# Conditioning phase: the sums of squares for the first norm move into the modulation-weight loop, with one arrival semaphore per chunk of x

A Trainium2 kernel in raw Bass, reviewed for correctness before it was run.

## The reference

~~~python
import jax, jax.numpy as jnp
from jax import lax
import numpy as np
D_MODEL = 1024
BATCH = 1
SEQ = 1024
DEPTH = 1
DEC_BATCH = 8
DEC_SEQ = 8
PAST_LEN = 8192
PAGE_SIZE = 128
CONV_DIM = D_MODEL // 2
CONV_W = 3
GLA_HEADS = 4
GLA_DK = D_MODEL // 2
GLA_DV = D_MODEL
GLA_HEAD_K = GLA_DK // GLA_HEADS
GLA_HEAD_V = GLA_DV // GLA_HEADS
GLA_GATE_RANK = 16
GLA_GATE_TAU = 16.0
GLA_CHUNK = 16
PEER_HEADS = 8
PEER_NKEYS = 128
PEER_EXPERTS = PEER_NKEYS * PEER_NKEYS
PEER_QDIM = 256
PEER_HALF = PEER_QDIM // 2
PEER_TOPK = 16
PEER_BLOCK = 128
N_MOD = 6
EPS = 1e-6
IN_SIZES = (CONV_DIM, CONV_DIM, CONV_DIM, GLA_DK, GLA_DK, GLA_DV, GLA_DV, D_MODEL, D_MODEL, GLA_GATE_RANK)
W_IN_COLS = sum(IN_SIZES)
kernel_name = "hybrid_conv_gla_peer_decoder_step"
def rms_norm(x, w):
    x32 = x.astype(jnp.float32)
    y = x32 * lax.rsqrt(jnp.mean(x32 * x32, axis=-1, keepdims=True) + EPS)
    return (y * w.astype(jnp.float32)).astype(x.dtype)
def short_conv(u, buf, w, bias):
    t = u.shape[1]
    full = jnp.concatenate([buf.astype(u.dtype), u], axis=1)
    y = bias + w[CONV_W - 1] * full[:, CONV_W - 1:CONV_W - 1 + t]
    for i in range(CONV_W - 1):
        y = y + w[i] * full[:, i:i + t]
    return y, full[:, t:].astype(buf.dtype)
def gla_chunked(q, k, v, log_a, s0):
    b, t, h, _ = q.shape
    dv = v.shape[-1]
    n_chunks = -(-t // GLA_CHUNK)
    pad = n_chunks * GLA_CHUNK - t
    def prep(a):
        a = jnp.pad(a.astype(jnp.float32), ((0, 0), (0, pad), (0, 0), (0, 0)))
        return a.reshape(b, n_chunks, GLA_CHUNK, h, a.shape[-1]).transpose(1, 0, 3, 2, 4)
    qc, kc, vc, gc = prep(q), prep(k), prep(v), prep(log_a)
    causal = jnp.tril(jnp.ones((GLA_CHUNK, GLA_CHUNK), dtype=bool))[None, None, :, :, None]
    def step(s, inp):
        qi, ki, vi, gi = inp
        cum = jnp.cumsum(gi, axis=2)
        o_inter = jnp.einsum('bhcd,bhde->bhce', qi * jnp.exp(cum), s)
        rel = cum[:, :, :, None, :] - cum[:, :, None, :, :]
        decay = jnp.exp(jnp.where(causal, rel, -jnp.inf))
        scores = jnp.einsum('bhid,bhjd,bhijd->bhij', qi, ki, decay)
        o = o_inter + jnp.einsum('bhij,bhje->bhie', scores, vi)
        last = cum[:, :, -1:, :]
        s_new = jnp.exp(last[:, :, 0, :])[..., None] * s + jnp.einsum('bhjd,bhje->bhde', ki * jnp.exp(last - cum), vi)
        return s_new, o
    s_fin, o = lax.scan(step, s0.astype(jnp.float32), (qc, kc, vc, gc))
    o = o.transpose(1, 0, 3, 2, 4).reshape(b, n_chunks * GLA_CHUNK, h, dv)[:, :t]
    return o, s_fin
def mixer(h, conv_buf, gla_state, w_in, conv_w, conv_b, w_alpha, b_alpha, gla_norm_w, w_proj_a, w_proj_b, w_out):
    bsz, t, _ = h.shape
    points = [int(p) for p in np.cumsum(IN_SIZES)[:-1]]
    bg, cg, hin, q, k, v, r, ga, gb, alow = jnp.split(h @ w_in, points, axis=-1)
    y_conv, new_buf = short_conv(cg * hin, conv_buf, conv_w, conv_b)
    branch_a = (bg * y_conv) @ w_proj_a
    log_a = jax.nn.log_sigmoid((alow @ w_alpha + b_alpha).astype(jnp.float32)) / GLA_GATE_TAU
    qh = q.reshape(bsz, t, GLA_HEADS, GLA_HEAD_K) * (GLA_HEAD_K ** -0.5)
    kh = k.reshape(bsz, t, GLA_HEADS, GLA_HEAD_K)
    vh = v.reshape(bsz, t, GLA_HEADS, GLA_HEAD_V)
    ah = log_a.reshape(bsz, t, GLA_HEADS, GLA_HEAD_K)
    o, s_new = gla_chunked(qh, kh, vh, ah, gla_state)
    o = rms_norm(o.astype(h.dtype), gla_norm_w.reshape(GLA_HEADS, GLA_HEAD_V))
    o = o.reshape(bsz, t, GLA_DV) * jax.nn.silu(r)
    branch_b = o @ w_proj_b
    merged = jax.nn.sigmoid(ga) * branch_a + jax.nn.sigmoid(gb) * branch_b
    return merged @ w_out, new_buf, s_new.astype(gla_state.dtype)
def peer(h, wq, subkeys, u_tab, v_tab):
    b, t, d = h.shape
    n = b * t
    nb = -(-n // PEER_BLOCK)
    tokens = jnp.pad(h.reshape(n, d), ((0, nb * PEER_BLOCK - n), (0, 0))).reshape(nb, PEER_BLOCK, d)
    def block(xb):
        q = (xb @ wq).reshape(PEER_BLOCK, PEER_HEADS, 2, PEER_HALF)
        s = jnp.einsum('thpd,hpkd->thpk', q, subkeys)
        sv, si = lax.top_k(s, PEER_TOPK)
        cand = (sv[:, :, 0, :, None] + sv[:, :, 1, None, :]).reshape(PEER_BLOCK, PEER_HEADS, PEER_TOPK * PEER_TOPK)
        cand_id = (si[:, :, 0, :, None] * PEER_NKEYS + si[:, :, 1, None, :]).reshape(PEER_BLOCK, PEER_HEADS, PEER_TOPK * PEER_TOPK)
        top_v, top_i = lax.top_k(cand, PEER_TOPK)
        expert = jnp.take_along_axis(cand_id, top_i, axis=-1)
        gate = jax.nn.softmax(top_v.astype(jnp.float32), axis=-1).astype(xb.dtype)
        act = jax.nn.gelu(jnp.einsum('thkd,td->thk', u_tab[expert], xb))
        return jnp.einsum('thk,thkd->td', gate * act, v_tab[expert])
    out = lax.map(block, tokens)
    return out.reshape(nb * PEER_BLOCK, d)[:n].reshape(b, t, d)
def decoder_layer(x, c, conv_buf, gla_state, params):
    (n_mix_pre, n_mix_post, n_ffn_pre, n_ffn_post, w_ada, b_ada, w_in, conv_w, conv_b,
     w_alpha, b_alpha, gla_norm_w, w_proj_a, w_proj_b, w_out, peer_wq, peer_subkeys, peer_u, peer_v) = params
    mod = (jax.nn.silu(c) @ w_ada + b_ada)[:, None, :]
    sh1, sc1, g1, sh2, sc2, g2 = jnp.split(mod, N_MOD, axis=-1)
    h = rms_norm(x, n_mix_pre) * (1.0 + sc1) + sh1
    m, new_buf, new_state = mixer(h, conv_buf, gla_state, w_in, conv_w, conv_b, w_alpha, b_alpha,
                                  gla_norm_w, w_proj_a, w_proj_b, w_out)
    x = x + g1 * rms_norm(m, n_mix_post)
    h = rms_norm(x, n_ffn_pre) * (1.0 + sc2) + sh2
    x = x + g2 * rms_norm(peer(h, peer_wq, peer_subkeys, peer_u, peer_v), n_ffn_post)
    return x, new_buf, new_state
def setup_inputs(seed: int = 0) -> dict:
    key = jax.random.key(seed)
    ks = jax.random.split(key, 26)
    def nrm(k, shape, scale):
        return jax.random.normal(k, shape, jnp.float32) * scale
    def gain(k, width):
        return 1.0 + nrm(k, (DEPTH, width), 0.05)
    return {
        'x_prompt': nrm(ks[0], (BATCH, SEQ, D_MODEL), 1.0),
        'x_sample': nrm(ks[1], (DEC_BATCH, DEC_SEQ, D_MODEL), 1.0),
        'c_prompt': nrm(ks[2], (BATCH, D_MODEL), 1.0),
        'c_sample': nrm(ks[3], (DEC_BATCH, D_MODEL), 1.0),
        'state_conv': nrm(ks[4], (DEPTH, DEC_BATCH, CONV_W - 1, CONV_DIM), 1.0),
        'state_gla': nrm(ks[5], (DEPTH, DEC_BATCH, GLA_HEADS, GLA_HEAD_K, GLA_HEAD_V), 1.0),
        'norm_mix_pre': gain(ks[6], D_MODEL),
        'norm_mix_post': gain(ks[7], D_MODEL),
        'norm_ffn_pre': gain(ks[8], D_MODEL),
        'norm_ffn_post': gain(ks[9], D_MODEL),
        'w_ada': nrm(ks[10], (DEPTH, D_MODEL, N_MOD * D_MODEL), 0.5 * D_MODEL ** -0.5),
        'b_ada': nrm(ks[11], (DEPTH, N_MOD * D_MODEL), 0.02),
        'w_in': nrm(ks[12], (DEPTH, D_MODEL, W_IN_COLS), D_MODEL ** -0.5),
        'conv_w': nrm(ks[13], (DEPTH, CONV_W, CONV_DIM), CONV_W ** -0.5),
        'conv_b': nrm(ks[14], (DEPTH, CONV_DIM), 0.02),
        'w_alpha': nrm(ks[15], (DEPTH, GLA_GATE_RANK, GLA_DK), GLA_GATE_RANK ** -0.5),
        'b_alpha': nrm(ks[16], (DEPTH, GLA_DK), 0.1),
        'gla_norm_w': gain(ks[17], GLA_DV),
        'w_proj_a': nrm(ks[18], (DEPTH, CONV_DIM, D_MODEL), CONV_DIM ** -0.5),
        'w_proj_b': nrm(ks[19], (DEPTH, GLA_DV, D_MODEL), GLA_DV ** -0.5),
        'w_out': nrm(ks[20], (DEPTH, D_MODEL, D_MODEL), D_MODEL ** -0.5),
        'peer_wq': nrm(ks[21], (DEPTH, D_MODEL, PEER_HEADS * PEER_QDIM), D_MODEL ** -0.5),
        'peer_subkeys': nrm(ks[22], (DEPTH, PEER_HEADS, 2, PEER_NKEYS, PEER_HALF), PEER_HALF ** -0.5),
        'peer_u': nrm(ks[23], (DEPTH, PEER_EXPERTS, D_MODEL), D_MODEL ** -0.5),
        'peer_v': nrm(ks[24], (DEPTH, PEER_EXPERTS, D_MODEL), PEER_HEADS ** -0.5),
    }
def reference(x_prompt, x_sample, c_prompt, c_sample, state_conv, state_gla,
              norm_mix_pre, norm_mix_post, norm_ffn_pre, norm_ffn_post, w_ada, b_ada,
              w_in, conv_w, conv_b, w_alpha, b_alpha, gla_norm_w, w_proj_a, w_proj_b, w_out,
              peer_wq, peer_subkeys, peer_u, peer_v):
    yp, ys = x_prompt, x_sample
    conv_p, gla_p, conv_s, gla_s = [], [], [], []
    n_prompt = x_prompt.shape[0]
    for l in range(DEPTH):
        params = (norm_mix_pre[l], norm_mix_post[l], norm_ffn_pre[l], norm_ffn_post[l], w_ada[l], b_ada[l],
                  w_in[l], conv_w[l], conv_b[l], w_alpha[l], b_alpha[l], gla_norm_w[l],
                  w_proj_a[l], w_proj_b[l], w_out[l], peer_wq[l], peer_subkeys[l], peer_u[l], peer_v[l])
        buf0 = jnp.zeros((n_prompt, CONV_W - 1, CONV_DIM), state_conv.dtype)
        s0 = jnp.zeros((n_prompt, GLA_HEADS, GLA_HEAD_K, GLA_HEAD_V), state_gla.dtype)
        yp, bp, sp = decoder_layer(yp, c_prompt, buf0, s0, params)
        ys, bs, ss = decoder_layer(ys, c_sample, state_conv[l], state_gla[l], params)
        conv_p.append(bp)
        gla_p.append(sp)
        conv_s.append(bs)
        gla_s.append(ss)
    return (yp, ys, jnp.stack(conv_p), jnp.stack(gla_p), jnp.stack(conv_s), jnp.stack(gla_s))
_drawn_inputs = setup_inputs
def setup_inputs(seed=0):
    import zlib
    import numpy as np
    out = dict(_drawn_inputs(seed))
    spreads = {}
    factors = {'norm_ffn_post': 3.907, 'conv_b': 2.772}
    for name, (base, spread) in spreads.items():
        noise = np.random.default_rng([zlib.crc32(name.encode()), seed]).standard_normal(out[name].shape)
        drawn = base * np.exp(spread * noise) if base else spread * noise
        out[name] = __import__('jax').numpy.asarray(drawn.astype(out[name].dtype))
    for name, factor in factors.items():
        out[name] = (out[name] * factor).astype(out[name].dtype)
    return out
~~~

## The kernel before

This version passed the check below.

Parts that the change does not touch are left out, as marked.

~~~python
import numpy as np
import concourse.bass as bass
from concourse import mybir
from concourse.alu_op_type import AluOpType as ALU
from contextlib import ExitStack
F32 = mybir.dt.float32
F32R = mybir.dt.float32r
BF16 = mybir.dt.bfloat16
U32 = mybir.dt.uint32
ACT = mybir.ActivationFunctionType
AX = mybir.AxisListType
P = 128
D = 1024
KD = D // P
SEQ = 1024
NSEQ, LSEQ = 8, 8
T = SEQ + NSEQ * LSEQ
NC = 1 + NSEQ
NT = -(-T // P)
TAIL = T - (NT - 1) * P
NST = NT - 1 + NSEQ
TB = [(0, 384), (384, 384), (768, 320)]
CC = D // 2 // P
CW = 3
H, DK, DV = 4, 128, 256
RANK = 16
TAU = 16.0
LV = 7
PH, NK, TOPK = 8, 128, 16
HK = PH * TOPK
GB = 64
NGB = T // GB
CP = 4
NSTEP = NK // CP
PICK_CHUNKS = 3
GATE_CHUNKS = 6
EPS = 1e-6
LOWEST = -3.0e38
class Steps:
    def __init__(self, eng, sem, base=0):
        self.eng, self.sem, self.base, self.n = eng, sem, base, 0
    def __call__(self, ins, passed=None):
        self.n += 1
        ins.then_inc(self.sem, 1)
        self.eng.wait_ge(self.sem, self.base + self.n)
        if passed is not None:
            self.eng.sem_inc(passed, 1)
def rows(t):
    return P if t < NT - 1 else TAIL
def per_sequence(ap):
    return ap[:, :, None].broadcast_to([P, NSEQ, LSEQ])
def chunk_masks():
    sums = np.zeros((2, LV + 2, P, P), np.float32)
    pairs = np.zeros((2, LV + 1, P, P), np.float32)
    j, i = np.arange(P)[:, None], np.arange(P)[None, :]
    for kind, (n, size) in enumerate([(P, P), (TAIL, LSEQ)]):
        ok = (j < n) & (i < n)
        for l in range(LV):
            half = 1 << l
            if 2 * half > size:
                continue
            mid = i // (2 * half) * (2 * half) + half
            sums[kind, l] = ok & (((i >= mid) & (j >= mid) & (j <= i)) | ((i < mid) & (j > i) & (j < mid)))
            pairs[kind, l] = ok & (i // (2 * half) == j // (2 * half)) & (i >= mid) & (j < mid)
        start = i // size * size
        sums[kind, LV] = ok & (j >= start) & (j <= i)
        sums[kind, LV + 1] = ok & (j > i) & (j < start + size)
        pairs[kind, LV] = ok & (i == j)
    return sums.transpose(2, 0, 1, 3).copy(), pairs.transpose(2, 0, 1, 3).copy()
class Scope:
    def __init__(self, nc, name):
        self.nc, self.name, self.tensors, self.engines, self.sems = nc, name, ExitStack(), ExitStack(), []
    def __enter__(self):
        return self
    def __exit__(self, *a):
        self.engines.close()
        if self.sems:
            self.nc.clear_and_free_semaphores(self.sems)
            self.nc.all_engine_barrier()
        self.tensors.close()
    def sb(self, name, shape, dt=F32):
        return self.tensors.enter_context(self.nc.sbuf_tensor(f"{self.name}_{name}", shape, dt))
    def ps(self, name, shape):
        return self.tensors.enter_context(self.nc.psum_tensor(f"{self.name}_{name}", shape, F32))
    def sem(self, name):
        self.sems.append(self.nc.alloc_semaphore(f"{self.name}_{name}"))
        return self.sems[-1]
    def block(self):
        return self.engines.enter_context(self.nc.Block())
def project3(nc, banks, w_hi, w_lo, rhs_hi, rhs_lo, nk):
    for bank, (t0, n) in zip(banks, TB):
        for k in range(nk):
            hi, lo = rhs_hi[:, k, t0:t0 + n], rhs_lo[:, k, t0:t0 + n]
            nc.tensor.matmul(bank[:, 0:n], w_hi[:, k, :], hi, start=(k == 0), stop=False)
            nc.tensor.matmul(bank[:, 0:n], w_hi[:, k, :], lo, start=False, stop=False)
            last = nc.tensor.matmul(bank[:, 0:n], w_lo[:, k, :], hi, start=False, stop=(k == nk - 1))
        yield last
def split(nc, pool, hi, lo, raw, high, low, count):
    nc.gpsimd.tensor_copy(hi, raw).then_inc(high, 1)
    pool.wait_ge(high, count)
    nc.gpsimd.tensor_tensor(lo, raw, hi.bitcast(F32), ALU.subtract).then_inc(low, 1)
def norm_squares(nc, act, s, src, sq, ready=None):
    for k in range(KD):
        if ready is not None:
            act.wait_ge(ready, k + 1)
        if k >= 2:
            act.wait_ge(s["summed"], k - 1)
        nc.scalar.activation(sq[:, k % 2, :], src[:, k, :], ACT.Square).then_inc(s["squared"], 1)
def norm_sums(nc, pe, s, ones, sq, banks):
    for k in range(KD):
        pe.wait_ge(s["squared"], k + 1)
        for bank, (t0, n) in zip(banks, TB):
            last = nc.tensor.matmul(bank[:, 0:n], ones[:, :], sq[:, k % 2, t0:t0 + n],
                                    start=(k == 0), stop=(k == KD - 1))
        last.then_inc(s["summed"], 1)
def norm_roots(nc, act, s, banks, root, eps, width=D, base=0):
    for bank, (t0, n) in zip(banks, TB):
        nc.scalar.activation(root[:, t0:t0 + n], bank[:, 0:n], ACT.Ln, bias=eps[:, 0:1],
                             scale=1.0 / width).then_inc(s["logged"], 1)
    act.wait_ge(s["logged"], base + len(TB))
    nc.scalar.activation(root[:, :], root[:, :], ACT.Exp, scale=-0.5).then_inc(s["rooted"], 1)
def norm_sems(sc, tag=""):
    return {n: sc.sem(tag + n) for n in ("squared", "summed", "logged", "rooted")}
def modulate(nc, step, out, src, rstd, tmp, gain, shift, done):
    for k in range(KD):
        if k >= 1:
            step.eng.wait_ge(done, k)
        step(nc.vector.tensor_tensor(tmp[:, :], src[:, k, :], rstd[:, :], ALU.mult))
        nc.vector.tensor_scalar(out[:, k, 0:SEQ], tmp[:, 0:SEQ], gain[:, k, 0:1], shift[:, k, 0:1],
                                ALU.mult, ALU.add)
        tail = tmp[:, SEQ:T].rearrange("p (s t) -> p s t", s=NSEQ)
        otail = out[:, k, SEQ:T].rearrange("p (s t) -> p s t", s=NSEQ)
        step(nc.vector.tensor_tensor(tail, tail, per_sequence(gain[:, k, 1:NC]), ALU.mult))
        nc.vector.tensor_tensor(otail, tail, per_sequence(shift[:, k, 1:NC]), ALU.add).then_inc(done, 1)
def residual(nc, step, x, m, rstd, tmp, gain, done):
    for k in range(KD):
        if k >= 1:
            step.eng.wait_ge(done, k)
        step(nc.vector.tensor_tensor(tmp[:, :], m[:, k, :], rstd[:, :], ALU.mult))
        tail = tmp[:, SEQ:T].rearrange("p (s t) -> p s t", s=NSEQ)
        step(nc.vector.tensor_tensor(tail, tail, per_sequence(gain[:, k, 1:NC]), ALU.mult))
        step(nc.vector.scalar_tensor_tensor(out=x[:, k, 0:SEQ], in0=tmp[:, 0:SEQ], scalar=gain[:, k, 0:1],
                                            in1=x[:, k, 0:SEQ], op0=ALU.mult, op1=ALU.add))
        nc.vector.tensor_tensor(x[:, k, SEQ:T], x[:, k, SEQ:T], tmp[:, SEQ:T], ALU.add).then_inc(done, 1)
def condition_phase(nc, A, G):
    with Scope(nc, "cond") as sc:
        WN = 512
        NL = 6 * D // WN
        NBUF = 3
        h_hi, h_lo = G["h_hi"], G["h_lo"]
        x = sc.sb("x", [P, KD, T])
        w = sc.sb("w", [P, NBUF, KD, WN])
        c = sc.sb("c", [P, KD, NC])
        sc_c = sc.sb("silu_c", [P, KD, NC])
        rows_mod = sc.sb("rows_mod", [NC, 2, WN])
        mod = sc.sb("mod", [P, 6 * KD, NC])
        bias = sc.sb("bias", [P, 6 * KD])
        gains = sc.sb("gains", [P, 4, KD])
        sq = sc.sb("sq", [P, 2, T])
        root = sc.sb("root", [P, T])
        tmp = sc.sb("tmp", [P, T])
        small_in, x_in, w_in = sc.sem("small_in"), sc.sem("x_in"), [sc.sem(f"w_in{b}") for b in range(NBUF)]
        sig, silu, w_used, r_out, t_mm, mod_out, own, ready, done, high, low = (sc.sem(n) for n in (
            "sig silu w_used r_out t_mm mod_out own ready done high low").split())
        ns = norm_sems(sc)
        PS = G["PS"]
        block = sc.block()
        NF = WN // P
        @block.sync
        def _(sp):
            for dst, src in ((c, A["cond"]), (bias, A["ada_bias"]), (gains, A["gains"])):
                sp.dma_start(dst[:], src).then_inc(small_in, 16)
            for n in range(NL):
                if n >= NBUF:
                    sp.wait_ge(w_used, n - NBUF + 1)
                sp.dma_start(w[:, n % NBUF], A["w_ada"][n]).then_inc(w_in[n % NBUF], 16)
                if n < KD:
                    sp.dma_start(x[:, n, :], A["x"][n]).then_inc(x_in, 16)
        @block.gpsimd
        def _(pool):
            nc.gpsimd.memset(G["ones"][:, :], 1.0).then_inc(ready, 1)
            nc.gpsimd.memset(G["eps"][:, :], EPS).then_inc(ready, 1)
            nc.gpsimd.memset(G["one"][:, :], 1.0).then_inc(ready, 1)
            nc.gpsimd.memset(G["ident"][:, :], 0.0).then_inc(ready, 1)
            pool.wait_ge(ready, 4)
            nc.gpsimd.affine_select(out=G["ident"][:, :], in_=G["ident"][:, :], compare_op=ALU.not_equal,
                                    fill=1.0, base=0, pattern=[[-1, P]], channel_multiplier=1).then_inc(ready, 1)
            nc.gpsimd.iota(G["iota"][:, :], [[1, P]], base=0, channel_multiplier=0,
                           allow_small_or_imprecise_dtypes=True).then_inc(ready, 1)
            for k in range(KD):
                pool.wait_ge(high, k + 1)
                nc.gpsimd.tensor_tensor(h_lo[:, k, :], x[:, k, :], h_hi[:, k, :].bitcast(F32), ALU.subtract)
        @block.scalar
        def _(act):
            act.wait_ge(small_in, 48)
            nc.scalar.activation(sc_c[:], c[:], ACT.Sigmoid).then_inc(sig, 1)
            for n in range(NL):
                act.wait_ge(w_used, n + 1)
                if n >= 2:
                    act.wait_ge(t_mm, n - 1)
                nc.scalar.activation(rows_mod[:, n % 2, :], PS[0:NC, n % 2, 0:WN], ACT.Copy).then_inc(r_out, 1)
            act.wait_ge(x_in, 16 * KD)
            norm_squares(nc, act, ns, x, sq)
            act.wait_ge(ready, 6)
            act.wait_ge(ns["summed"], KD)
            norm_roots(nc, act, ns, [PS[:, b] for b in (4, 5, 6)], root, G["eps"])
            for k in range(KD):
                act.wait_ge(done, k + 1)
                nc.scalar.activation(h_hi[:, k, :], x[:, k, :], ACT.Copy).then_inc(high, 1)
        @block.tensor
        def _(pe):
            pe.wait_ge(ready, 6)
            pe.wait_ge(silu, 1)
            def transposes(n):
                pe.wait_ge(r_out, n + 1)
                if n >= 2:
                    pe.wait_ge(mod_out, n - 1)
                for f in range(NF):
                    last = nc.tensor.transpose(PS[:, 2 + n % 2, f * NC:(f + 1) * NC],
                                               rows_mod[:, n % 2, f * P:(f + 1) * P], G["ident"][0:NC, 0:NC])
                last.then_inc(t_mm, 1)
            for n in range(NL):
                pe.wait_ge(w_in[n % NBUF], 16 * (n // NBUF) + 16)
                if n >= 2:
                    pe.wait_ge(r_out, n - 1)
                for k in range(KD):
                    last = nc.tensor.matmul(PS[0:NC, n % 2, 0:WN], sc_c[:, k, :], w[:, n % NBUF, k, :],
                                            start=(k == 0), stop=(k == KD - 1))
                last.then_inc(w_used, 1)
                if n:
                    transposes(n - 1)
            transposes(NL - 1)
            norm_sums(nc, pe, ns, G["ones"], sq, [PS[:, b] for b in (4, 5, 6)])
        @block.vector
        def _(dve):
            step = Steps(dve, own)
            dve.wait_ge(sig, 1)
            nc.vector.tensor_tensor(sc_c[:], sc_c[:], c[:], ALU.mult).then_inc(silu, 1)
            dve.wait_ge(small_in, 48)
            for n in range(NL):
                dve.wait_ge(t_mm, n + 1)
                nc.vector.tensor_tensor(mod[:, n * NF:(n + 1) * NF, :],
                                        PS[:, 2 + n % 2, 0:NF * NC].rearrange("p (b c) -> p b c", c=NC),
                                        bias[:, n * NF:(n + 1) * NF][:, :, None].broadcast_to([P, NF, NC]),
                                        ALU.add).then_inc(mod_out, 1)
            dve.wait_ge(mod_out, NL)
            for n, (shift, scale, gate) in enumerate(((0, 1, 2), (3, 4, 5))):
                seg = lambda q: mod[:, q * KD:(q + 1) * KD, :]
                g = lambda q: gains[:, q, :][:, :, None].broadcast_to([P, KD, NC])
                step(nc.vector.scalar_tensor_tensor(out=G["gain"][:, n], in0=seg(scale), scalar=1.0, in1=g(2 * n),
                                                    op0=ALU.add, op1=ALU.mult))
                step(nc.vector.tensor_tensor(G["gate"][:, n], seg(gate), g(2 * n + 1), ALU.mult))
                step(nc.vector.tensor_copy(G["shift"][:, n], seg(shift)))
            dve.wait_ge(ns["rooted"], 1)
            modulate(nc, step, x, x, root, tmp, G["gain"][:, 0], G["shift"][:, 0], done)
def heads_phase(nc, A, G):
    with Scope(nc, "gla") as sc:
        NW = 6
        NSLOT = 4
        SLOT = (0, 1, 2, 3, 0, 1)
        h_hi, h_lo, PS = G["h_hi"], G["h_lo"], G["PS"]
        w = sc.sb("w", [P, 2, KD, P])
        w_hi, w_lo = sc.sb("w_hi", [P, NSLOT, KD, P], F32R), sc.sb("w_lo", [P, NSLOT, KD, P], F32R)
        lw_hi, lw_lo = sc.sb("lw_hi", [P, KD, RANK], F32R), sc.sb("lw_lo", [P, KD, RANK], F32R)
        low = sc.sb("low", [RANK + 1, NT * P])
        w_alpha = sc.sb("w_alpha", [RANK + 1, H * DK])
        gnorm = sc.sb("gnorm", [P, 2 * H])
        q, k = sc.sb("q", [P, T]), sc.sb("k", [P, T])
        v = sc.sb("v", [P, NT, DV])
        g_hi, g_lo = sc.sb("g_hi", [P, NT, DK], F32R), sc.sb("g_lo", [P, NT, DK], F32R)
        soft = sc.sb("soft", [P, NT, DK])
        w_low = soft[:, 0, :].rearrange("p (k r) -> p k r", k=KD)
        r = sc.sb("r", [P, 2, T])
        o = sc.sb("o", [P, 2, T])
        E = sc.sb("E", [P, 2, LV + 2, P])
        Qc = sc.sb("Qc", [P, 3, P])
        decayed = sc.sb("decayed", [P, 4])
        least = r[:].rearrange("p e t -> p (e t)")[:, 0:NT * DK].rearrange("p (t d) -> p t d", d=DK)
        sT = sc.sb("sT", [P, P])
        kT = sc.sb("kT", [P, P])
        seq_rows = sc.sb("seq_rows", [TAIL, NSEQ])
        S = sc.sb("S", [P, DV])
        Ss = sc.sb("Ss", [P, NSEQ, DV])
        odd = Ss[:].rearrange("p s e -> p (s e)").rearrange("p (n l i) -> p n l i", n=2, i=P)
        Q2 = (sc.sb("Q", [P, LV, P]), odd[:, 0, 0:LV])
        K2 = (sc.sb("K", [P, LV + 1, P]), odd[:, 1, 0:LV + 1])
        sums, pairs = sc.sb("sums", [P, LV + 2, P], F32R), sc.sb("pairs", [P, LV + 1, P])
        sums_s, pairs_s = sc.sb("sums_s", [TAIL, LV + 2, TAIL], F32R), sc.sb("pairs_s", [TAIL, LV + 1, TAIL])
        SUMS, PAIRS = (sums, sums_s), (pairs, pairs_s)
        prod = soft[:, 0:LV + 1, :]
        kTs = E[0:TAIL, 1, 0:NSEQ, :]
        sg = v[:].rearrange("p t e -> p (t e)")[:, 0:2 * T].rearrange("p (e t) -> p e t", e=2)
        flat = soft[:].rearrange("p t d -> p (t d)")[:, 0:T]
        names = ("small_in low_in low_ready low_mm q_mm k_mm q_out k_out z_mm z_min z_abs g_ready v_mm v_out r_mm r_out r_sig "
                 "e_mm e_exp qk s_mm s_red t_mm t_out o_mm o_out st_mm st_out kts st_in st_saved st_free "
                 "sq_ready sums own act_own scaled normed o_free ob_saved high low_part passed lw_high lw_low "
                 "logged rooted masked masks_set g_high").split()
        M = {n: sc.sem(n) for n in names}
        w_in = [sc.sem(f"w_in{b}") for b in range(2)]
        block = sc.block()
        bank = lambda b: PS[:, b]
        tiles = [(t, rows(t), 0 if t < NT - 1 else 1) for t in range(NT)]
        assert NT % 2
        @block.sync
        def _(sp):
            sp.sem_inc(M["st_free"], 1)
            sp.sem_inc(M["o_free"], 1)
            sp.dma_start(w_low, A["w_low"]).then_inc(M["low_in"], 16)
            def bring(i, b):
                sp.dma_start(w[:, b % 2], A["w_heads"][i, b]).then_inc(w_in[b % 2], 16)
            for b in range(2):
                bring(0, b)
            for dst, src in ((w_alpha, A["w_alpha"]), (gnorm, A["gla_norm"]),
                             (seq_rows, A["seq_rows"]), (E[:, 0], A["mask_sums"][:, 0]), (pairs, A["mask_pairs"][:, 0]),
                             (E[0:TAIL, 1, :, 0:TAIL], A["mask_sums"][0:TAIL, 1, :, 0:TAIL]),
                             (pairs_s, A["mask_pairs"][0:TAIL, 1, :, 0:TAIL])):
                sp.dma_start(dst[:], src).then_inc(M["small_in"], 16)
            for b in range(2, NW):
                sp.wait_ge(M["low_part"], b - 1)
                bring(0, b)
            def states(i):
                sp.wait_ge(M["s_mm"], NT * i + NT - 1)
                sp.dma_start(Ss[:], A["state"][i]).then_inc(M["st_in"], 16)
            def put(i):
                sp.wait_ge(M["st_out"], NST * (i + 1))
                sp.dma_start(A["out_gla_p"][i], S[:]).then_inc(M["st_saved"], 16)
                sp.dma_start(A["out_gla_s"][i], Ss[:]).then_inc(M["st_saved"], 16)
                sp.wait_ge(M["st_saved"], 32 * (i + 1))
                sp.sem_inc(M["st_free"], 1)
                sp.wait_ge(M["normed"], 2 * (i + 1))
                sp.dma_start(A["ob"][i], o[:]).then_inc(M["ob_saved"], 16)
            with sp.Fori(1, H) as i:
                for b in range(4):
                    sp.wait_ge(M["low_part"], NW * i + b - 1)
                    bring(i, b)
                states(i - 1)
                put(i - 1)
                for b in range(4, NW):
                    sp.wait_ge(M["low_part"], NW * i + b - 1)
                    bring(i, b)
                sp.wait_ge(M["ob_saved"], 16 * i)
                sp.sem_inc(M["o_free"], 1)
            states(H - 1)
            put(H - 1)
            sp.wait_ge(M["ob_saved"], 16 * H)
        @block.gpsimd
        def _(pool):
            pool.wait_ge(M["low_in"], 16)
            split(nc, pool, lw_hi[:], lw_lo[:], w_low[:], M["lw_high"], M["lw_low"], 1)
            with pool.Fori(0, H) as i:
                for b in range(NW):
                    pool.wait_ge(w_in[b % 2], 16 * (NW // 2 * i + b // 2) + 16)
                    if b < 2:
                        pool.wait_ge(M["r_mm"], 6 * i + 3 * b + 3)
                    elif b < 4:
                        pool.wait_ge(M["v_mm"], NT * i + NT)
                    else:
                        pool.wait_ge((M["q_mm"], M["k_mm"])[b - 4], 3 * i + 3)
# ... lines 359 to 361 left out
        def _(pe):
# ... lines 363 to 373 left out
            with pe.Fori(0, H) as i:
# ... lines 375 to 436 left out
                for t, n, kind in tiles:
                    Q, K = Q2[t % 2], K2[t % 2]
# ... lines 439 to 475 left out
                for b, (t0, n) in enumerate(TB):
                    for e, src in enumerate((q, k)):
                        last = nc.tensor.matmul(PS[:, 3 + b, 0:n], G["ones"][:, :], src[:, t0:t0 + n],
                                                start=(e == 0), stop=(e == 1))
                last.then_inc(M["sums"], 1)
        @block.scalar
        def _(act):
            act.sem_inc(M["rooted"], 1)
            act.wait_ge(M["small_in"], 112)
            nc.scalar.activation(sums[:], E[:, 0], ACT.Copy).then_inc(M["masks_set"], 1)
            nc.scalar.activation(sums_s[:], E[0:TAIL, 1, :, 0:TAIL], ACT.Copy).then_inc(M["masks_set"], 1)
# ... lines 487 to 548 left out
        def _(dve):
            dve.wait_ge(M["small_in"], 112)
            nc.vector.memset(low[:, :], 1.0).then_inc(M["own"], 1)
            dve.wait_ge(M["own"], 1)
# ... lines 553 to 556 left out
            OWN = 4
# ... lines 558 to 640 left out
class Weights:
    def __init__(self, sc, blocks, used, sources):
# ... lines 643 to 645 left out
        self.high, self.low, self.passed = sc.sem("w_high"), sc.sem("w_low"), sc.sem("w_passed")
        self.landed = [sc.sem(f"w_in{b}") for b in range(blocks)]
    def bring(self, sp, steps, between=None):
        def step(i, later=True):
# ... lines 650 to 670 left out
    def split(self, nc, pool, steps):
        pool.wait_ge(self.low, self.n)
        with pool.Fori(1, steps) as i:
            for b, src in enumerate(self.sources):
# ... lines 675 to 679 left out
                split(nc, pool, self.hi[:, b, 0:nk], self.lo[:, b, 0:nk], self.raw[:, b, 0:nk], self.high, self.low,
                      self.n * i + b + 1)
    def project(self, nc, pe, i, b, banks, rhs_hi, rhs_lo, nk=KD):
        pe.wait_ge(self.low, self.n * i + b + 1)
        return project3(nc, banks, self.hi[:, b], self.lo[:, b], rhs_hi, rhs_lo, nk)
def split_inputs(nc, sc, tag, hi, lo, raw, source, chunks):
    slots = raw.shape[1]
    landed = [sc.sem(f"{tag}_in{b}") for b in range(slots)]
    high, low = sc.sem(f"{tag}_high"), sc.sem(f"{tag}_low")
    def fetch(sp):
        for k in range(chunks):
            if k >= slots:
                sp.wait_ge(low, k - slots + 1)
            sp.dma_start(raw[:, k % slots, :], source(k)).then_inc(landed[k % slots], 16)
    def highs(act):
        for k in range(chunks):
            act.wait_ge(landed[k % slots], 16 * (k // slots) + 16)
            nc.scalar.activation(hi[:, k, :], raw[:, k % slots, :], ACT.Copy).then_inc(high, 1)
    def lows(dve):
        for k in range(chunks):
            dve.wait_ge(high, k + 1)
            nc.vector.tensor_tensor(lo[:, k, :], raw[:, k % slots, :], hi[:, k, :].bitcast(F32), ALU.subtract).then_inc(low, 1)
    return fetch, highs, lows, low
def conv_phase(nc, A, G):
    with Scope(nc, "conv") as sc:
        NB = 6
        PS = G["PS"]
# ... lines 707 to 712 left out
        last_p, last_s = sc.sb("last_p", [P, CC, CW - 1]), sc.sb("last_s", [P, CC, NSEQ, CW - 1])
        small_in, c_mm, h_mm, b_mm, c_out, u_out, b_out, conv_out, own, saved = (sc.sem(n) for n in (
            "small_in c_mm h_mm b_mm c_out u_out b_out conv_out own saved").split())
        w = Weights(sc, 3, lambda b: ((c_mm, h_mm, b_mm)[b], 3, 3), [lambda i, b=b: A["w_conv"][i, b] for b in range(3)])
        block = sc.block()
        sets = lambda n: [PS[:, 3 * (n % 2) + b] for b in range(3)]
        OPS = 3 + 2 * CW
        @block.sync
        def _(sp):
            def small(sp):
                for dst, src in ((taps, A["conv_w"]), (cbias, A["conv_b"]), (past, A["conv_state"])):
                    sp.dma_start(dst[:], src).then_inc(small_in, 16)
            w.bring(sp, CC, between=small)
            sp.wait_ge(conv_out, CC + 1)
# ... lines 727 to 762 left out
        def _(dve):
            dve.sem_inc(u_out, 3)
            dve.sem_inc(conv_out, 1)
            w.first_lows(nc, dve)
            dve.wait_ge(small_in, 48)
            step = Steps(dve, own)
            step(nc.vector.memset(up[:, 0:CW - 1], 0.0))
# ... lines 770 to 801 left out
def gate_phase(nc, A, G):
    with Scope(nc, "side") as sc:
        PS = G["PS"]
# ... lines 805 to 904 left out
def out_phase(nc, A, G):
    with Scope(nc, "out") as sc:
        NB = 2
# ... lines 908 to 910 left out
        m_hi, m_lo = G["h_hi"], G["h_lo"]
        sq = sc.sb("sq", [P, 2, T])
        root, tmp = sc.sb("root", [P, T]), sc.sb("tmp", [P, T])
        x_in, mm, m_out, own, saved, high, low = (sc.sem(n) for n in "x_in mm m_out own saved high low".split())
        x2_done, h2_done = sc.sem("x2_done"), sc.sem("h2_done")
        n1, n2 = norm_sems(sc, "post_"), norm_sems(sc, "pre_")
# ... lines 917 to 920 left out
        def _(sp):
            w.bring(sp, KD // NB)
            for k in range(KD):
                sp.wait_ge(low, k + 1)
                sp.dma_start(x[:, k, :], A["x"][k]).then_inc(x_in, 16)
            for k in range(KD):
                sp.wait_ge(x2_done, k + 1)
# ... lines 928 to 936 left out
        def _(pe):
# ... lines 938 to 943 left out
            pe.wait_ge(m_out, 6 + 3 * KD)
            norm_sums(nc, pe, n1, G["ones"], sq, sets(0))
            norm_sums(nc, pe, n2, G["ones"], sq, sets(1))
        @block.scalar
        def _(act):
# ... lines 949 to 959 left out
            act.wait_ge(m_out, 6 + 3 * KD)
            norm_squares(nc, act, n1, m, sq)
            act.wait_ge(n1["summed"], KD)
            norm_roots(nc, act, n1, sets(0), root, G["eps"])
            norm_squares(nc, act, n2, x, sq, x2_done)
            act.wait_ge(n2["summed"], KD)
            norm_roots(nc, act, n2, sets(1), root, G["eps"])
# ... lines 967 to 970 left out
        def _(dve):
            step = Steps(dve, own)
            for k in range(KD):
# ... lines 974 to 976 left out
                nc.vector.tensor_tensor(m_lo[:, k, :], merged[:, k, :], m_hi[:, k, :].bitcast(F32),
                                        ALU.subtract).then_inc(low, 1)
            dve.wait_ge(x_in, 16 * KD)
            dve.wait_ge(n1["rooted"], 1)
            residual(nc, step, x, m, root, tmp, G["gate"][:, 0], x2_done)
            dve.wait_ge(n2["rooted"], 1)
            modulate(nc, step, m, x, root, tmp, G["gain"][:, 1], G["shift"][:, 1], h2_done)
def stream_weights(sp, steps, w, w_in, used, sources):
    for b, src in enumerate(sources):
        sp.dma_start(w[:, b, 0:src(0).shape[1]], src(0)).then_inc(w_in[b], 16)
    with sp.Fori(1, steps) as i:
        for b, src in enumerate(sources):
            mm, first, more = used(b)
            sp.wait_ge(mm, more * (i - 1) + first)
            sp.dma_start(w[:, b, 0:src(0).shape[1]], src(i)).then_inc(w_in[b], 16)
def keys_phase(nc, A, G):
    with Scope(nc, "keys") as sc:
        NB = 2
        PS = G["PS"]
# ... lines 996 to 1002 left out
        best, place = sc.sb("best", [P, NT, TOPK]), sc.sb("place", [P, NT, TOPK], U32)
        w_in = [sc.sem(f"w_in{b}") for b in range(NB)]
        sub_in, q_mm, q_out, s_mm, s_out, own, listed, passed, high, low, q_free, passed_pool = (sc.sem(n) for n in (
            "sub_in q_mm q_out s_mm s_out own listed passed high low q_free passed_pool").split())
        block = sc.block()
        sets = lambda n: [PS[:, 3 * (n % 2) + b] for b in range(3)]
        SB = ((6, 0), (1, 3))
        pairbank = lambda n: (PS[:, 6:8, :], PS[:, 1:3, :])[n].rearrange("p b (t d) -> p (b t) d", d=NK)
        lone = lambda n: PS[0:TAIL, (0, 3)[n], 0:NK]
        OPS = 5
        @block.sync
        def _(sp):
            stream_weights(sp, PH, w, w_in, lambda b: (low, b + 1, NB), [lambda i, b=b: A["w_query"][2 * i + b] for b in range(NB)])
        @block.tensor
        def _(pe):
# ... lines 1018 to 1033 left out
        def _(pool):
            pool.wait_ge(low, NB)
            with pool.Fori(1, PH) as i:
                for n in range(NB):
                    pool.wait_ge(w_in[n], 16 * i + 16)
                    pool.wait_ge(q_free, NB * i + n + 1)
                    pool.sem_inc(passed_pool, 1)
                    split(nc, pool, w_hi[:, n], w_lo[:, n], w[:, n], high, low, NB * i + n + 1)
        @block.scalar
        def _(act):
# ... lines 1044 to 1046 left out
            for n in range(NB):
                act.wait_ge(w_in[n], 16)
                nc.scalar.activation(w_hi[:, n], w[:, n], ACT.Copy).then_inc(high, 1)
            with act.Fori(0, PH) as i:
# ... lines 1051 to 1094 left out
class Hidden:
    def __init__(self, sc, A, G, slots, banks, first):
        self.A, self.G, self.slots, self.banks, self.first, self.PS = A, G, slots, banks, first, G["PS"]
        self.u = sc.sb("u", [P, slots, KD, P])
        self.hi, self.lo = sc.sb("u_hi", [P, slots, KD, P], F32R), sc.sb("u_lo", [P, slots, KD, P], F32R)
# ... lines 1100 to 1113 left out
    def multiply(self, nc, pe, n, slot, b):
        t0, m = TB[b]
        if b == 0:
            pe.wait_ge(self.low, n + 1)
        pe.wait_ge(self.out, 3 * n + b + 3 * self.slots - len(self.banks) + 1)
        out, h_hi, h_lo = self.PS[:, self.banks[b], 0:m], self.G["h_hi"], self.G["h_lo"]
        for k in range(KD):
            hi, lo = h_hi[:, k, t0:t0 + m], h_lo[:, k, t0:t0 + m]
# ... lines 1122 to 1125 left out
    def gelu(self, nc, act, n, slot, b):
# ... lines 1127 to 1129 left out
        act.wait_ge(self.mm, 3 * n + b + 1)
        nc.scalar.activation(self.ge[:, slot, t0:t0 + m], self.PS[:, self.banks[b], 0:m],
                             ACT.Gelu_apprx_tanh).then_inc(self.out, 1)
    def credits(self, act, sp):
# ... lines 1134 to 1143 left out
def pick_phase(nc, A, G):
    with Scope(nc, "pick") as sc:
        PS = G["PS"]
# ... lines 1147 to 1155 left out
        NS = PICK_CHUNKS
        hid = Hidden(sc, A, G, NS, (1, 2, 3), 0)
        block = sc.block()
        OPS = 18
# ... lines 1160 to 1164 left out
        def _(sp):
            hid.credits(None, sp)
            for c in range(NS):
                hid.bring(sp, c, c, 0, reuse=False)
            def move(i, chunks):
                if chunks == NS:
                    for c in range(NS - 1):
                        hid.bring(sp, NS * (i + 1) + c, c, None)
                for c in range(chunks):
                    hid.put(sp, NS * i + c, c)
                if chunks == NS:
                    hid.bring(sp, NS * (i + 1) + NS - 1, NS - 1, None)
                for c in range(chunks):
                    hid.landed(sp, c, i)
            tiles(sp, move)
        @block.gpsimd
        def _(pool):
            def parts(i, chunks):
                for c in range(chunks):
                    hid.split(nc, pool, NS * i + c, c, i)
            tiles(pool, parts)
        @block.tensor
        def _(pe):
            def work(i, chunks):
                for c in range(chunks):
                    for b in range(len(TB)):
                        hid.multiply(nc, pe, NS * i + c, c, b)
# ... lines 1192 to 1198 left out
        def _(act):
            act.sem_inc(t_out, 1)
            hid.credits(act, None)
            def work(i, chunks):
                for c in range(chunks):
                    for b in range(len(TB)):
                        hid.gelu(nc, act, NS * i + c, c, b)
# ... lines 1206 to 1255 left out
def gates_phase(nc, A, G):
    with Scope(nc, "gates") as sc:
        PS, routeT = G["PS"], G["routeT"]
        NG, TG = 4, 4
# ... lines 1260 to 1268 left out
        NB = 4
        hid = Hidden(sc, A, G, 2, (4, 5, 6), PICK_CHUNKS * NT - 1)
        block = sc.block()
        PER = GB // TG
# ... lines 1273 to 1368 left out
def experts_phase(nc, A, G):
    with Scope(nc, "exp") as sc:
# ... lines 1371 to 1379 left out
        NW, NV, NBANK = CP * len(TB), KD * len(TB), 8
# ... lines 1381 to 1492 left out
def final_phase(nc, A, G):
    with Scope(nc, "fin") as sc:
        PS, acc = G["PS"], G["acc"]
        x = sc.sb("x", [P, KD, T])
        sq = sc.sb("sq", [P, 2, T])
        root, tmp = sc.sb("root", [P, T]), sc.sb("tmp", [P, T])
        x_in, own, done, saved = (sc.sem(n) for n in "x_in own done saved".split())
        ns = norm_sems(sc)
        block = sc.block()
        banks = [PS[:, b] for b in range(3)]
        @block.sync
        def _(sp):
            sp.dma_start(x[:], A["x2"]).then_inc(x_in, 16)
            for k in range(KD):
                sp.wait_ge(done, k + 1)
# ... lines 1508 to 1510 left out
        def _(act):
            norm_squares(nc, act, ns, acc, sq)
            act.wait_ge(ns["summed"], KD)
            norm_roots(nc, act, ns, banks, root, G["eps"])
        @block.tensor
        def _(pe):
            norm_sums(nc, pe, ns, G["ones"], sq, banks)
        @block.vector
        def _(dve):
            step = Steps(dve, own)
            dve.wait_ge(x_in, 16)
            dve.wait_ge(ns["rooted"], 1)
            residual(nc, step, x, acc, root, tmp, G["gate"][:, 1], done)
def hybrid_decoder(nc, A):
    with Scope(nc, "all") as top:
        G = {"PS": top.ps("PS", [P, 8, 512])}
        for name, shape in (("ones", [P, P]), ("ident", [P, P]), ("iota", [P, NK]), ("eps", [P, 1]), ("one", [P, 1]),
                            ("gain", [P, 2, KD, NC]), ("shift", [P, 2, KD, NC]), ("gate", [P, 2, KD, NC])):
            G[name] = top.sb(name, shape)
# ... lines 1530 to 1556 left out
def arrange(i):
    i = {k: np.asarray(v) for k, v in i.items()}
    sizes = (D // 2, D // 2, D // 2, H * DK, H * DK, H * DV, H * DV, D, D, RANK)
    cuts = np.cumsum((0,) + sizes)
    part = [i["w_in"][0][:, a:b] for a, b in zip(cuts[:-1], cuts[1:])]
    bg, cg, hin, q, k, v, r, ga, gb = (blocks_of(p) for p in part[:9])
    x = np.concatenate([i["x_prompt"].reshape(SEQ, D), i["x_sample"].reshape(NSEQ * LSEQ, D)]).T
# ... lines 1564 to 1589 left out
_OUTS = {"out_y": (P, KD, T), "out_conv_p": (P, CC, CW - 1), "out_conv_s": (P, CC, NSEQ, CW - 1),
         "out_gla_p": (H, DK, DV), "out_gla_s": (H, DK, NSEQ, DV)}
_SCRATCH = {"ob": (H, P, 2, T), "a_in": (P, CC, T), "sig": (KD, P, 2, T), "x2": (P, KD, T), "gm": (NGB, P, NK, GB), "hid": (NK, P, T)}
def kernel(**inputs):
# ... lines 1594 to 1597 left out
    for name, a in arrange(inputs).items():
        arrays[f"in_{name}"] = a
        A[name] = nc.dram_tensor(f"in_{name}", a.shape, F32, kind="ExternalInput").ap()
    for name, shape in _OUTS.items():
        A[name] = nc.dram_tensor(name, shape, F32, kind="ExternalOutput").ap()
    for name, shape in _SCRATCH.items():
        A[name] = nc.dram_tensor(f"scratch_{name}", shape, F32, kind="Internal").ap()
# ... lines 1605 to 1613 left out
~~~

## The change

The first RMS norm's sum of squares used to start only after all twelve blocks of `w_ada` had been multiplied. The change runs it inside that loop: ScalarE squares one chunk of x per trip from n = 2, and TensorE adds it into PSUM banks 4 to 6 one trip later. To start on a chunk as soon as it lands, each chunk of x gets its own DMA semaphore. `norm_squares` and `norm_sums` take a `chunks` argument, so their other callers keep the full loop.

~~~diff
--- before.py
+++ after.py
@@ -98,17 +98,17 @@
 def split(nc, pool, hi, lo, raw, high, low, count):
     nc.gpsimd.tensor_copy(hi, raw).then_inc(high, 1)
     pool.wait_ge(high, count)
     nc.gpsimd.tensor_tensor(lo, raw, hi.bitcast(F32), ALU.subtract).then_inc(low, 1)
-def norm_squares(nc, act, s, src, sq, ready=None):
-    for k in range(KD):
+def norm_squares(nc, act, s, src, sq, ready=None, chunks=range(KD)):
+    for k in chunks:
         if ready is not None:
             act.wait_ge(ready, k + 1)
         if k >= 2:
             act.wait_ge(s["summed"], k - 1)
         nc.scalar.activation(sq[:, k % 2, :], src[:, k, :], ACT.Square).then_inc(s["squared"], 1)
-def norm_sums(nc, pe, s, ones, sq, banks):
-    for k in range(KD):
+def norm_sums(nc, pe, s, ones, sq, banks, chunks=range(KD)):
+    for k in chunks:
         pe.wait_ge(s["squared"], k + 1)
         for bank, (t0, n) in zip(banks, TB):
             last = nc.tensor.matmul(bank[:, 0:n], ones[:, :], sq[:, k % 2, t0:t0 + n],
                                     start=(k == 0), stop=(k == KD - 1))
@@ -158,13 +158,14 @@
         gains = sc.sb("gains", [P, 4, KD])
         sq = sc.sb("sq", [P, 2, T])
         root = sc.sb("root", [P, T])
         tmp = sc.sb("tmp", [P, T])
-        small_in, x_in, w_in = sc.sem("small_in"), sc.sem("x_in"), [sc.sem(f"w_in{b}") for b in range(NBUF)]
+        small_in, w_in = sc.sem("small_in"), [sc.sem(f"w_in{b}") for b in range(NBUF)]
         sig, silu, w_used, r_out, t_mm, mod_out, own, ready, done, high, low = (sc.sem(n) for n in (
             "sig silu w_used r_out t_mm mod_out own ready done high low").split())
         ns = norm_sems(sc)
         PS = G["PS"]
+        x_in = [sc.sem(f"x_in{k}") for k in range(KD)]
         block = sc.block()
         NF = WN // P
         @block.sync
         def _(sp):
@@ -174,9 +175,9 @@
                 if n >= NBUF:
                     sp.wait_ge(w_used, n - NBUF + 1)
                 sp.dma_start(w[:, n % NBUF], A["w_ada"][n]).then_inc(w_in[n % NBUF], 16)
                 if n < KD:
-                    sp.dma_start(x[:, n, :], A["x"][n]).then_inc(x_in, 16)
+                    sp.dma_start(x[:, n, :], A["x"][n]).then_inc(x_in[n], 16)
         @block.gpsimd
         def _(pool):
             nc.gpsimd.memset(G["ones"][:, :], 1.0).then_inc(ready, 1)
             nc.gpsimd.memset(G["eps"][:, :], EPS).then_inc(ready, 1)
@@ -198,10 +199,11 @@
                 act.wait_ge(w_used, n + 1)
                 if n >= 2:
                     act.wait_ge(t_mm, n - 1)
                 nc.scalar.activation(rows_mod[:, n % 2, :], PS[0:NC, n % 2, 0:WN], ACT.Copy).then_inc(r_out, 1)
-            act.wait_ge(x_in, 16 * KD)
-            norm_squares(nc, act, ns, x, sq)
+                if 2 <= n < KD + 2:
+                    act.wait_ge(x_in[n - 2], 16)
+                    norm_squares(nc, act, ns, x, sq, chunks=(n - 2,))
             act.wait_ge(ready, 6)
             act.wait_ge(ns["summed"], KD)
             norm_roots(nc, act, ns, [PS[:, b] for b in (4, 5, 6)], root, G["eps"])
             for k in range(KD):
@@ -228,10 +230,11 @@
                                             start=(k == 0), stop=(k == KD - 1))
                 last.then_inc(w_used, 1)
                 if n:
                     transposes(n - 1)
+                if 3 <= n < KD + 3:
+                    norm_sums(nc, pe, ns, G["ones"], sq, [PS[:, b] for b in (4, 5, 6)], chunks=(n - 3,))
             transposes(NL - 1)
-            norm_sums(nc, pe, ns, G["ones"], sq, [PS[:, b] for b in (4, 5, 6)])
         @block.vector
         def _(dve):
             step = Steps(dve, own)
             dve.wait_ge(sig, 1)
~~~

## The check

The check is the build for the chip, then a run in the instruction-level simulator with its race detector on. The run must end, and the outputs must be finite and agree with the reference within bounds. The ways it can end:

A. it passes
B. a data race: two accesses to the same memory (SBUF, PSUM or DRAM) that nothing orders, a PSUM bank conflict among them
C. a semaphore race: a wait that different increments can meet, or an increment or clear that is not ordered with a wait and can change what the wait sees
D. deadlock or hang: instructions wait on each other for ever, whether the build finds the cycle, the simulator stops, or the run times out
E. NaN or inf turns up in an output or on the way
F. wrong values: finite, but they differ from the reference by more than the check allows
G. a read of memory that was never written or still holds another tile's data, or an access out of bounds
H. the build refuses the kernel: no space, an operand or instruction that the hardware rules do not allow, or a check of the builder such as low-precision accumulation
I. the chip stops the program with an error

## The review, before the run

Constants: NL = 12, NBUF = 3, KD = 8. ScalarE handles k = n-2 for n = 2..9. TensorE handles k = n-3 for n = 3..10. Both cover k = 0..7 once, in ascending order, inside twelve trips. `start=(k == 0)` and `stop=(k == KD - 1)` still fall on the first and last chunk.

**Deadlock** is the main risk, because two engines now wait on each other inside one loop.
- TensorE trip n waits `squared >= n-2`, which ScalarE gives at the end of its trip n-1. That trip needs `w_used >= n` (TensorE trip n-1), `t_mm >= n-2` (`transposes(n-3)`, TensorE trip n-2), and x chunk n-3.
- Its `sq` wait there is `summed >= n-4`, which TensorE trip n-2 meets through chunk n-5.
- ScalarE trip n waits `summed >= n-3`, which chunk n-4 meets in TensorE trip n-1. ScalarE already needed `w_used >= n+1`, from TensorE trip n.
- `transposes(n-1)` waits `r_out >= n`, and ScalarE posts that before its square in the same trip.
- SP issues x chunk k at its trip k, which needs only `w_used >= k-2`. ScalarE asks for that chunk at trip k+2.

Every wait points to earlier work, so there is no cycle. The last trip of TensorE has no norm chunk, and `transposes(NL - 1)` follows as before.

**sq double buffer.** The write of `sq[:, k % 2]` waits `summed >= k-1`, which means chunk k-2 has been read. TensorE's read waits `squared >= k+1`. Only ScalarE increments `squared` and only TensorE increments `summed`, each in order.

**x arrival.** Each `x_in[k]` receives one DMA of 16 and is waited for at 16, so no increment of another transfer can meet the wait. The Trainium skill's page on DMA says completions of different transfers can mix in one semaphore. All eight are waited for by ScalarE before `norm_roots`.

**x rewritten in place.** `modulate` writes x on VectorE after `rooted`. ScalarE sets `rooted` after `summed >= 8`, which follows all eight squares and therefore all eight landings. VectorE and GpSimd inherit the arrival through that chain, as before.

**PSUM.** Modulation products use banks 0 and 1, transposes banks 2 and 3, norm sums banks 4, 5 and 6. The accumulation in 4 to 6 now stays open across other matmuls. The skill's PSUM page says a starting matmul clears status bits only in its own bank and quadrants, so the open groups keep their partial sums. ScalarE reads 4 to 6 only after `summed >= KD`. Its reads of banks 0 and 1 and VectorE's reads of banks 2 and 3 keep their `r_out` and `mod_out` guards.

**rows_mod.** The guard `t_mm >= n-1` still precedes each rewrite, and the added square touches only `sq`.

**Constants.** TensorE waits `ready >= 6` before its loop, so `ones` is set. ScalarE still waits `ready >= 6` before it uses `eps`.

**Other callers.** The out and final phases pass at most `ready` positionally. `chunks` is last with a full-range default, so their behaviour is unchanged.

**Semaphores.** Seven more in this scope makes about 27 in all, fewer than the heads phase already holds. The names `x_in0..7` clash with nothing.

**Numerics.** The order of chunks within each bank is unchanged, so the sums are the same. No shape or dtype changes.

The place that deserves the least trust is the ring of `w_used`, `r_out`, `t_mm`, `squared` and `summed` between ScalarE and TensorE; the trip numbers above close it.

Chances: A 95%, B 1.5%, C 0.7%, D 1%, E 0.3%, F 0.7%, G 0.3%, H 0.4%, I 0.1%.
Forecast: A.

## The result

The version passed the check.

## Which parts matter

Each of these was run through the same check:

- the change without its part at lines 162 to 162 (from `small_in, x_in, w_in = sc.sem("small_in"), sc.sem("x_in"), [sc.sem(f"w`) of the kernel before: passed the check

## Why

The version passed. All of the conditioning phase that the change touches is printed, so the order can be read from the lines.

**The ring between ScalarE and TensorE.** In code order, TensorE's trip n first increments `w_used`, then runs `transposes(n - 1)`, then sums chunk n-3. ScalarE's trip n first waits `act.wait_ge(w_used, n + 1)`, copies `rows_mod`, then squares chunk n-2.

- Take n = 5. TensorE waits `squared >= 3`, which is chunk 2, squared in ScalarE's trip 4. That trip needs `w_used >= 5`, given in TensorE's trip 4.
- ScalarE's trip 5 squares chunk 3 and waits `summed >= 2`, met by chunk 1 in TensorE's trip 4.
- `transposes(4)` also waits `mod_out >= 3`. VectorE gives that after `t_mm >= 3`, posted by `transposes(2)` in TensorE's trip 3.

Each of these waits is met by work that needs TensorE only up to trip 4. If TensorE summed chunk n-1 in trip n, that chunk would be squared only in ScalarE's trip n+1. That trip needs `w_used >= n + 2` from TensorE's next trip, so both engines would stop. Not run.

**Chunk coverage.** `2 <= n < KD + 2` and `3 <= n < KD + 3` each give chunks 0 to 7 once, within twelve trips. An upper bound of `KD` in TensorE's test would stop at chunk 4. `summed` would then stop at 5 and ScalarE would hang in trip 9, where chunk 7 waits `summed >= 6`. Not run.

**Arrival of x.** Each DMA of x has its own counter, `then_inc(x_in[n], 16)`, and the wait is `act.wait_ge(x_in[n - 2], 16)`. The old single counter was waited for only at its total, `16 * KD`, where mixing did no harm. Partial waits on one counter can be met by increments of a later transfer that is in flight together with the counted one. Not run.

**The sq pair.** `act.wait_ge(s["summed"], k - 1)` holds the write of chunk k until chunk k-2 has been read from the same half. The test `k >= 2` uses the absolute chunk number, so it still works when each call passes a single chunk. The same holds for `start=(k == 0)` and `stop=(k == KD - 1)`. A local index counted from zero in each call would have restarted the sum every trip. Not run.

**PSUM.** The sums stay open in banks 4, 5 and 6 over several trips. The modulation products start groups only in banks 0 and 1, and the transposes write banks 2 and 3. No start therefore clears the open sums.

**x rewritten in place.** VectorE's `modulate` waits `rooted`. ScalarE posts it only after `summed` reaches `KD`, which implies eight squares and eight landings.

**The run with a part left out.** Keeping the old line that begins `small_in, x_in, w_in = sc.sem("small_in")` also passed. It allocates one more semaphore, whose name is rebound by `x_in = [sc.sem(f"x_in{k}") for k in range(KD)]` before any engine block uses it. That edit is tidying only.

No run separates the per-chunk semaphores, the trip offsets or the bank choice. Whether the change saves time is not shown.

## On a chip

The simulator pass does not show how the eight x transfers complete on silicon, nor whether the overlap gains time. The Trainium skill's PSUM page reports that engines working in different banks run clean on trn2, and by the code this phase keeps its concurrent PSUM work in different banks. No chip run is shown.

## The review in hindsight

The forecast was right. The deciding step was counting the ring by trip: "TensorE trip n waits `squared >= n-2`, which ScalarE gives at the end of its trip n-1", followed by the reverse wait on `summed`. The check of `x_in` was also apt, because it named how completions of different transfers can mix in one semaphore.

There is a gap. The ring was declared closed with "Every wait points to earlier work", yet the deadlock paragraph never works through the `mod_out` wait inside `transposes`, which brings VectorE into the ring. Counting it gives VectorE's trip n-3 after `transposes(n-3)`, so the conclusion stands.

The review also did not say that the old declaration line could have stayed without failing the check, as the run without that part shows. A leftover allocation there would be rebound before use.

## What to carry to other kernels

When a reduction is moved into a loop that already couples two engines, number the trips and check that the consumer never asks for a chunk which the producer reaches only after a signal that the consumer posts later than that wait. When a wait for the total becomes a wait per chunk, give each transfer in flight its own semaphore, since increments of two transfers can mix in one counter. Keep the first and last flags, and the buffer-reuse waits, tied to the absolute chunk number. Make sure no other group starts in a PSUM bank while the sum there is open.
